# A change to a kernel

A Trainium2 kernel in Tile. Each change is traced through the code before it is run; then its result is given, and at the end why.

## The inputs

From the reference program:

~~~python
D_MODEL = 2048
BATCH = 1
SEQ = 256
DEPTH = 1
CHUNK = 64
N_MEM = 256
MIX_WIDTH = D_MODEL
CONV_CH = MIX_WIDTH // 2
CONV_WIDTH = 31
SGU_CH = MIX_WIDTH - CONV_CH
SGU_GROUPS = 8
SGU_GROUP_DIM = SGU_CH // SGU_GROUPS
GMLP_CHUNK = 128
XA_HEADS = 4
XA_HEAD_DIM = D_MODEL // XA_HEADS
D_FF = 5632
MACARON_SCALE = 0.5
RMS_EPS = 1e-6
LN_EPS = 1e-5
kernel_name = "hybrid_conformer_conv_gmlp_macaron"
_drawn_inputs = setup_inputs
def setup_inputs(seed: int = 0) -> dict:
    key = jax.random.key(seed)
    ks = jax.random.split(key, 32)
    L, D, F = DEPTH, D_MODEL, D_FF
    def nrm(k, shape, fan_in):
        return jax.random.normal(k, shape, jnp.float32) * (fan_in ** -0.5)
    def gain(k, shape):
        return 1.0 + 0.05 * jax.random.normal(k, shape, jnp.float32)
    def bias(k, shape, s=0.02):
        return s * jax.random.normal(k, shape, jnp.float32)
    return {
        "x": jax.random.normal(ks[0], (BATCH, SEQ, D), jnp.float32),
        "mem": jax.random.normal(ks[1], (BATCH, N_MEM, D), jnp.float32),
        "ffn1_norm": gain(ks[2], (L, D)),
        "ffn1_w_in": nrm(ks[3], (L, D, 2 * F), D),
        "ffn1_w_out": nrm(ks[4], (L, F, D), F),
        "mix_norm": gain(ks[5], (L, D)),
        "w_mix_in": nrm(ks[6], (L, D, 2 * CONV_CH + 2 * SGU_CH), D),
        "conv_w": nrm(ks[7], (L, CONV_WIDTH, CONV_CH), CONV_WIDTH),
        "conv_b": bias(ks[8], (L, CONV_CH)),
        "conv_ln_g": gain(ks[9], (L, CONV_CH)),
        "conv_ln_b": bias(ks[10], (L, CONV_CH)),
        "sgu_ln_g": gain(ks[11], (L, SGU_CH)),
        "sgu_ln_b": bias(ks[12], (L, SGU_CH)),
        "sgu_w": nrm(ks[13], (L, SGU_GROUPS, GMLP_CHUNK, GMLP_CHUNK), GMLP_CHUNK),
        "sgu_b": 1.0 + 0.1 * jax.random.normal(ks[14], (L, SGU_GROUPS, GMLP_CHUNK), jnp.float32),
        "out_norm_conv": gain(ks[15], (L, CONV_CH)),
        "out_norm_sgu": gain(ks[16], (L, SGU_CH)),
        "w_mix_out": nrm(ks[17], (L, MIX_WIDTH, D), MIX_WIDTH),
        "xattn_norm": gain(ks[18], (L, D)),
        "mem_norm": gain(ks[19], (L, D)),
        "w_q": nrm(ks[20], (L, D, D), D),
        "w_kv": nrm(ks[21], (L, D, 2 * D), D),
        "w_o": nrm(ks[22], (L, D, D), D),
        "ffn2_norm": gain(ks[23], (L, D)),
        "ffn2_w_in": nrm(ks[24], (L, D, 2 * F), D),
        "ffn2_w_out": nrm(ks[25], (L, F, D), F),
        "final_norm": gain(ks[26], (D,)),
    }
def setup_inputs(seed=0):
    import zlib
    import numpy as np
    out = dict(_drawn_inputs(seed))
    spreads = {}
    factors = {'conv_b': 2.772,
     'conv_ln_b': 5.714,
     'sgu_ln_g': 3.541,
     'sgu_ln_b': 8.0,
     'xattn_norm': 8.0,
     'mem_norm': 8.0,
     'ffn2_norm': 3.941}
    for name, (base, spread) in spreads.items():
        noise = np.random.default_rng([zlib.crc32(name.encode()), seed]).standard_normal(out[name].shape)
        drawn = base * np.exp(spread * noise) if base else spread * noise
        out[name] = __import__('jax').numpy.asarray(drawn.astype(out[name].dtype))
    for name, factor in factors.items():
        out[name] = (out[name] * factor).astype(out[name].dtype)
    return out
~~~

## The kernel

This version passes the check below.

~~~python
from collections import deque
from contextlib import ExitStack
import numpy as np
import concourse.bass as bass
import concourse.tile as tile
from concourse import mybir
from concourse._compat import with_exitstack
from concourse.masks import make_identity
F32 = mybir.dt.float32
F32R = mybir.dt.float32r
AF = mybir.ActivationFunctionType
ALU = mybir.AluOpType
AX = mybir.AxisListType
P = 128
D = 2048
T = 256
M = 256
F = 5632
KD = D // P
KF = F // P
CC = 1024
NCT = CC // P
TAPS = 31
PAD = TAPS - 1
HEADS = 4
HD = D // HEADS
KH = HD // P
RMS_EPS = 1e-6
LN_EPS = 1e-5
SCALE = float(HD) ** -0.5
PV_SIZES = [
    ("ffn1_norm", KD), ("mix_norm", KD), ("xattn_norm", KD), ("mem_norm", KD), ("ffn2_norm", KD),
    ("conv_b", NCT), ("conv_ln_g", NCT), ("conv_ln_b", NCT), ("out_norm_conv", NCT),
    ("out_norm_sgu", NCT), ("conv_w", NCT * TAPS),
]
PV = {}
_at = 0
for _n, _s in PV_SIZES:
    PV[_n] = (_at, _s)
    _at += _s
NPV = _at
def cuts(n, most):
    parts = -(-n // most)
    at, out = 0, []
    for i in range(parts):
        size = n // parts + (i < n % parts)
        out.append((at, size))
        at += size
    return out
@with_exitstack
def layer(ctx: ExitStack, tc: tile.TileContext, a: dict):
    nc = tc.nc
    out = a["out"]
    const = ctx.enter_context(tc.tile_pool(name="const", bufs=1))
    big = ctx.enter_context(tc.tile_pool(name="big", bufs=2))
    wraw = ctx.enter_context(tc.tile_pool(name="wraw", bufs=4))
    whl = ctx.enter_context(tc.tile_pool(name="whl", bufs=3))
    ev = ctx.enter_context(tc.tile_pool(name="ev", bufs=2))
    st = ctx.enter_context(tc.tile_pool(name="st", bufs=1))
    ps = ctx.enter_context(tc.tile_pool(name="ps", bufs=6, space=bass.MemoryType.PSUM))
    pa = ctx.enter_context(tc.tile_pool(name="pa", bufs=2, space=bass.MemoryType.PSUM))
    later = deque()
    budget = [0.0]
    newest = [None]
    def put(cost, *parts):
        later.extend((cost, p) for p in parts)
    def beside(us):
        budget[0] = min(budget[0] + us, us) if later else 0.0
        while later and budget[0] > 0:
            cost, part = later.popleft()
            with tc.issue_after(newest[0].ins):
                part()
            budget[0] -= cost
    def finish():
        while later:
            later.popleft()[1]()
    def weights(src, kk, n, hl=None):
        raw = wraw.tile([P, 1024], F32, name="raw")
        size = kk * n
        nc.sync.dma_start(out=raw[:, :size].rearrange("p (k n) -> p k n", n=n), in_=src)
        if hl is None:
            hl = whl.tile([P, 2, 1024], F32R, name="hl")
        nc.scalar.copy(out=hl[:, 0, :size], in_=raw[:, :size])
        newest[0] = nc.vector.tensor_tensor(
            out=hl[:, 1, :size], in0=raw[:, :size], in1=hl[:, 0, :size].bitcast(F32), op=ALU.subtract
        )
        v = hl[:, :, :size].rearrange("p two (k n) -> p two k n", n=n)
        return v[:, 0], v[:, 1]
    def split(hi, lo, x):
        nc.scalar.copy(out=hi, in_=x)
        nc.vector.tensor_tensor(out=lo, in0=x, in1=hi.bitcast(F32), op=ALU.subtract)
    def product(acc, w_hi, w_lo, x_hl, first, last):
        nc.tensor.matmul(acc, lhsT=w_hi, rhs=x_hl, start=first, stop=False, skip_group_check=True)
        nc.tensor.matmul(acc[:, 0], lhsT=w_lo, rhs=x_hl[:, 0], start=False, stop=last, skip_group_check=True)
    def product_joint(acc, w_hi, w_lo, x_hl, first, last):
        d = acc[:, 0]
        nc.tensor.matmul(d, lhsT=w_hi, rhs=x_hl[:, 0], start=first, stop=False, skip_group_check=True)
        nc.tensor.matmul(d, lhsT=w_hi, rhs=x_hl[:, 1], start=False, stop=False, skip_group_check=True)
        nc.tensor.matmul(d, lhsT=w_lo, rhs=x_hl[:, 0], start=False, stop=last, skip_group_check=True)
    def product_part(acc, w, k0, kk, x_hl, per, first, last, joint=False):
        hi, lo = weights(w[:, k0:k0 + kk, :], kk, P)
        for k in range(kk):
            f, l = first and k == 0, last and k == kk - 1
            (product_joint if joint else product)(acc, hi[:, k], lo[:, k], x_hl(k0 + k), f, l)
        beside(per)
    def gemm_t(w, x_hl, per=0.0, acc=None, ks=None, joint=False):
        return ahead([w], x_hl, per, [acc], ks, joint)[0]
    def ahead(ws, x_hl, per=0.0, accs=None, ks=None, joint=False, end=True):
        started = accs is not None and accs[0] is not None
        if not started:
            accs = [ps.tile([P, 2, 256], F32, name="acc") for _ in ws]
        ks = ks or cuts(ws[0].shape[1], 8)
        for i, (k0, kk) in enumerate(ks):
            for w, acc in zip(ws, accs):
                product_part(acc, w, k0, kk, x_hl, per, i == 0 and not started, end and i == len(ks) - 1, joint)
        return accs
    def gemm_n(w, x_hl, per=0.0):
        acc = [ps.tile([P, 2, 256], F32, name="acc").rearrange("p a b -> p (a b)") for _ in range(2)]
        nk = w.shape[1]
        for k0 in range(0, nk, 2):
            kk = min(2, nk - k0)
            hi, lo = weights(w[:, k0:k0 + kk, :], kk, 512)
            for k in range(kk):
                x = x_hl(k0 + k)
                for t in range(2):
                    s = slice(t * P, (t + 1) * P)
                    nc.tensor.matmul(acc[t], lhsT=x[:, 0, s], rhs=hi[:, k], start=k0 + k == 0, stop=False)
                    nc.tensor.matmul(acc[t], lhsT=x[:, 0, s], rhs=lo[:, k], start=False, stop=False)
                    nc.tensor.matmul(acc[t], lhsT=x[:, 1, s], rhs=hi[:, k], start=False, stop=k0 + k == nk - 1)
            beside(per)
        return acc
    def joined(acc, dst):
        nc.scalar.copy(out=dst, in_=acc[:, 1])
        nc.vector.tensor_tensor(out=dst, in0=dst, in1=acc[:, 0], op=ALU.add)
    ones = const.tile([P, P], F32, name="ones")
    nc.vector.memset(ones, 1.0)
    ident = const.tile([P, P], F32, name="ident")
    make_identity(nc, ident)
    pv = const.tile([P, NPV], F32, name="pv")
    xT = const.tile([P, KD, T], F32, name="xT")
    def col(name, k):
        return pv[:, PV[name][0] + k:PV[name][0] + k + 1]
    def inverse_root(dst, src, scale, eps):
        n = dst.shape[-1]
        v = st.tile([P, n], F32, name=f"rv{n}")
        t = st.tile([P, n], F32, name=f"rt{n}")
        nc.vector.tensor_scalar(out=v, in0=src, scalar1=scale, scalar2=eps, op0=ALU.mult, op1=ALU.add)
        nc.scalar.activation(out=t, in_=v, func=AF.Sqrt)
        nc.vector.reciprocal(out=dst, in_=t)
        nc.vector.tensor_tensor(out=t, in0=dst, in1=dst, op=ALU.mult)
        nc.vector.scalar_tensor_tensor(out=t, in0=t, scalar=-0.5, in1=v, op0=ALU.mult, op1=ALU.mult)
        nc.vector.scalar_tensor_tensor(out=dst, in0=t, scalar=1.5, in1=dst, op0=ALU.add, op1=ALU.mult)
    def square_into(acc, x, first):
        if first:
            nc.scalar.activation(out=acc, in_=x, func=AF.Square)
        else:
            sq = ev.tile([P, T], F32, name="sq")
            nc.scalar.activation(out=sq, in_=x, func=AF.Square)
            nc.vector.tensor_tensor(out=acc, in0=acc, in1=sq, op=ALU.add)
    def over_partitions(acc):
        tot = pa.tile([P, 2, T], F32, name="aux")
        nc.tensor.matmul(tot[:, 0], lhsT=ones, rhs=acc, start=True, stop=True)
        return tot[:, 0]
    def rms_rows(acc, n, name):
        r = st.tile([P, T], F32, name=name)
        inverse_root(r, over_partitions(acc), 1.0 / n, RMS_EPS)
        return r
    def rms_cols(acc, n, name):
        tot = pa.tile([P, 2, T], F32, name="aux")
        for t in range(2):
            nc.tensor.matmul(tot[:, 0, t:t + 1], lhsT=acc[:, t * P:(t + 1) * P], rhs=ones[:, 0:1], start=True, stop=True)
        r = st.tile([P, 2], F32, name=name)
        inverse_root(r, tot[:, 0, 0:2], 1.0 / n, RMS_EPS)
        return r
    def gained(dst, k, x, g):
        nc.scalar.activation(out=dst[:, k, 0], in_=x, func=AF.Copy, scale=g)
        nc.vector.scalar_tensor_tensor(
            out=dst[:, k, 1], in0=x, scalar=g, in1=dst[:, k, 0].bitcast(F32), op0=ALU.mult, op1=ALU.subtract
        )
    def gained_tile(norm):
        return big.tile([P, KD, 2, T], F32R, name="x_hl", tag="S")
    def residual(acc, f, scale, x_hl, norm, ss):
        for half in range(2):
            nc.vector.scalar_tensor_tensor(
                out=xT[:, f], in0=acc[:, half], scalar=scale, in1=xT[:, f], op0=ALU.mult, op1=ALU.add
            )
        gained(x_hl, f, xT[:, f], col(norm, f))
        square_into(ss, xT[:, f], f == 0)
    def swiglu_in(x_hl, root, w_in, hA, hB, first, hold, per):
        waiting = []
        r = None
        for j in range(KF):
            if j == 0:
                accs = first()
            else:
                accs = [gemm_t(w_in[j, i], lambda k: x_hl[:, k], per=per) for i in range(2)]
            waiting.append((j, accs))
            if j < hold:
                continue
            if r is None:
                r = root()
            for i, (gate, up) in waiting:
                tg = ev.tile([P, T], F32, name="tg")
                tu = ev.tile([P, T], F32, name="tu")
                joined(gate, tg)
                nc.vector.tensor_tensor(out=tg, in0=tg, in1=r, op=ALU.mult)
                nc.scalar.activation(out=tg, in_=tg, func=AF.Silu)
                joined(up, tu)
                nc.vector.tensor_tensor(out=tu, in0=tu, in1=r, op=ALU.mult)
                nc.vector.tensor_tensor(out=tu, in0=tu, in1=tg, op=ALU.mult)
                dst = hA[:, i] if i < KD else hB[:, i - KD]
                split(dst[:, 0], dst[:, 1], tu)
            waiting = []
    def h_of(hA, hB):
        return lambda k: hA[:, k] if k < KD else hB[:, k - KD]
    x_hl = gained_tile("ffn1_norm")
    ss = st.tile([P, T], F32, name="ss", bufs=2)
    def first_pair():
        accs = [ps.tile([P, 2, 256], F32, name="acc") for _ in range(2)]
        head = PV["mix_norm"][0]
        for k0 in range(0, KD, 2):
            nc.sync.dma_start(out=xT[:, k0:k0 + 2], in_=a["xT"][:, k0:k0 + 2])
            if k0 == 0:
                nc.scalar.dma_start(out=pv[:, :head], in_=a["pv"][:, :head])
            if k0 == 4:
                nc.scalar.dma_start(out=pv[:, head:], in_=a["pv"][:, head:])
            raw = wraw.tile([P, 1024], F32, name="raw")
            hl = whl.tile([P, 2, 1024], F32R, name="hl")
            nc.sync.dma_start(
                out=raw[:, :512].rearrange("p (g k n) -> p g k n", g=2, k=2),
                in_=a["ffn1_w_in"][0][:, :, k0:k0 + 2, :].rearrange("g p k n -> p g k n"),
            )
            for k in range(k0, k0 + 2):
                gained(x_hl, k, xT[:, k], col("ffn1_norm", k))
            split(hl[:, 0, :512], hl[:, 1, :512], raw[:, :512])
            w = hl[:, :, :512].rearrange("p two (g k n) -> p two g k n", g=2, k=2)
            for k in range(2):
                for g in range(2):
                    product(accs[g], w[:, 0, g, k], w[:, 1, g, k], x_hl[:, k0 + k], k0 + k == 0, k0 + k == KD - 1)
        return accs
    def x_squares(k):
        return lambda: square_into(ss, xT[:, k], k == 0)
    with tc.tile_pool(name="ffn1", bufs=1) as pool:
        hA = big.tile([P, KD, 2, T], F32R, name="hA", tag="S")
        hB = pool.tile([P, KF - KD, 2, T], F32R, name="hB")
        sm = st.tile([P, T], F32, name="sm")
        def memory_squares(c):
            def go():
                raw = wraw.tile([P, 1024], F32, name="raw")
                nc.sync.dma_start(out=raw, in_=a["memT"][:, 4 * c:4 * c + 4].rearrange("p k t -> p (k t)"))
                for k in range(4):
                    square_into(sm, raw[:, k * M:(k + 1) * M], c == 0 and k == 0)
            return go
        put(0.34, *[x_squares(k) for k in range(KD)])
        put(1.4, *[memory_squares(c) for c in range(4)])
        swiglu_in(x_hl, lambda: rms_rows(ss, D, "r_x"), a["ffn1_w_in"], hA, hB, first_pair, 1, 1.4)
        finish()
        r_m = rms_rows(sm, D, "r_m")
        r_mt = rms_cols(sm, D, "r_mt")
        x_hl = gained_tile("mix_norm")
        ss = st.tile([P, T], F32, name="ss", bufs=2)
        for f in range(KD):
            acc = gemm_t(a["ffn1_w_out"][f], h_of(hA, hB))
            residual(acc, f, 0.5, x_hl, "mix_norm", ss)
    with tc.tile_pool(name="mid", bufs=1) as mid:
        kT = mid.tile([P, KD, M], F32, name="kT")
        vv = mid.tile([P, 2, D], F32, name="vv")
        with tc.tile_pool(name="mix", bufs=1) as pool:
            wT = pool.tile([P, NCT, P], F32, name="wT")
            gb = pool.tile([P, 2, CC], F32, name="gb", tag="eight")
            bs = pool.tile([P, NCT, P], F32, name="bs")
            nc.sync.dma_start(out=wT, in_=a["sgu_wT"])
            nc.vector.memset(wT[64:128, :, 0:64], 0.0)
            nc.sync.dma_start(out=gb, in_=a["sgu_ln"].partition_broadcast(P))
            nc.sync.dma_start(out=bs, in_=a["sgu_b"].partition_broadcast(P))
            m_hl = big.tile([P, KD, 2, M], F32R, name="m_hl", tag="S")
            def memory_parts(c):
                def go():
                    raw = wraw.tile([P, 1024], F32, name="raw")
                    nc.sync.dma_start(out=raw, in_=a["memT"][:, 4 * c:4 * c + 4].rearrange("p k t -> p (k t)"))
                    for k in range(4):
                        gained(m_hl, 4 * c + k, raw[:, k * M:(k + 1) * M], col("mem_norm", 4 * c + k))
                return go
            put(1.6, *[memory_parts(c) for c in range(4)])
            y = pool.tile([P, NCT, T], F32, name="y")
            mu = st.tile([P, T], F32, name="mu")
            def tap(j, pad, i, half):
                w = col("conv_w", j * TAPS + i)
                def go():
                    if i == 0:
                        nc.vector.tensor_scalar(
                            out=y[:, j], in0=pad[:, i:i + T], scalar1=w, scalar2=col("conv_b", j),
                            op0=ALU.mult, op1=ALU.add,
                        )
                    elif i == 1:
                        nc.vector.tensor_scalar(out=half, in0=pad[:, i:i + T], scalar1=w, scalar2=None, op0=ALU.mult)
                    else:
                        d = y[:, j] if i % 2 == 0 else half
                        nc.vector.scalar_tensor_tensor(
                            out=d, in0=pad[:, i:i + T], scalar=w, in1=d, op0=ALU.mult, op1=ALU.add
                        )
                return go
            def conv_sum(j, half):
                def go():
                    nc.vector.tensor_tensor(out=y[:, j], in0=y[:, j], in1=half, op=ALU.add)
                    if j == 1:
                        nc.vector.tensor_tensor(out=mu, in0=y[:, 0], in1=y[:, 1], op=ALU.add)
                    elif j > 1:
                        nc.vector.tensor_tensor(out=mu, in0=mu, in1=y[:, j], op=ALU.add)
                return go
            for j in range(NCT):
                ws = [a["w_mix_in"][j], a["w_mix_in"][NCT + j]]
                if j == 0:
                    accs = ahead(ws, lambda k: x_hl[:, k], per=1.0, joint=True)
                    r_x = rms_rows(ss, D, "r_x")
                    r_t = rms_cols(ss, D, "r_t")
                else:
                    accs = [gemm_t(w, lambda k: x_hl[:, k], per=1.0, joint=True) for w in ws]
                tv = ev.tile([P, T], F32, name="tg")
                tg = ev.tile([P, T], F32, name="tu")
                nc.vector.tensor_tensor(out=tg, in0=accs[1][:, 0], in1=r_x, op=ALU.mult)
                nc.scalar.activation(out=tg, in_=tg, func=AF.Sigmoid)
                nc.vector.tensor_tensor(out=tv, in0=accs[0][:, 0], in1=r_x, op=ALU.mult)
                pad = pool.tile([P, PAD + T], F32, name="pad", bufs=6)
                half = pool.tile([P, T], F32, name="half", bufs=2)
                nc.gpsimd.memset(pad[:, 0:PAD], 0.0)
                nc.vector.tensor_tensor(out=pad[:, PAD:], in0=tv, in1=tg, op=ALU.mult)
                put(0.4, *[tap(j, pad, i, half) for i in range(TAPS)])
                put(0.7, conv_sum(j, half))
            c_state = {}
            def conv_mean():
                c_state["mu"] = over_partitions(mu)
            def conv_centre(j):
                def go():
                    nc.vector.scalar_tensor_tensor(
                        out=y[:, j], in0=c_state["mu"], scalar=-1.0 / CC, in1=y[:, j], op0=ALU.mult, op1=ALU.add
                    )
                    if j == 0:
                        c_state["ss"] = st.tile([P, T], F32, name="ss", bufs=2)
                    square_into(c_state["ss"], y[:, j], j == 0)
                return go
            def conv_deviation():
                c_state["r"] = st.tile([P, T], F32, name="r_c")
                inverse_root(c_state["r"], over_partitions(c_state["ss"]), 1.0 / CC, LN_EPS)
            def conv_swish(j):
                def go():
                    nc.vector.tensor_tensor(out=y[:, j], in0=y[:, j], in1=c_state["r"], op=ALU.mult)
                    nc.scalar.activation(
                        out=y[:, j], in_=y[:, j], func=AF.Silu, scale=col("conv_ln_g", j), bias=col("conv_ln_b", j)
                    )
                    if j == 0:
                        c_state["ss"] = st.tile([P, T], F32, name="ss", bufs=2)
                    square_into(c_state["ss"], y[:, j], j == 0)
                return go
            def conv_rms():
                c_state["r"] = rms_rows(c_state["ss"], CC, "r_c")
            def out_parts(j, src, norm, at, r):
                def go():
                    t = ev.tile([P, T], F32, name="tg")
                    nc.vector.scalar_tensor_tensor(
                        out=t, in0=src[:, j], scalar=col(norm, j), in1=r(), op0=ALU.mult, op1=ALU.mult
                    )
                    split(at()[:, 0], at()[:, 1], t)
                return go
            vs = pool.tile([P, 2, CC], F32, name="vs")
            for n in range(2):
                acc = gemm_n(a["w_mix_v"][n], lambda k: x_hl[:, k], per=1.35)
                for t in range(2):
                    nc.scalar.activation(
                        out=vs[:, t, n * 512:(n + 1) * 512], in_=acc[t], func=AF.Gelu, scale=r_t[:, t:t + 1]
                    )
            mv = [st.tile([P, 2], F32, name=f"mv{t}") for t in range(2)]
            def gate_stats(t):
                def go():
                    stats = st.tile([P, 2, 6], F32, name=f"stats{t}")
                    for n in range(2):
                        nc.vector.bn_stats(out=stats[:, n], in_=vs[:, t, n * 512:(n + 1) * 512])
                    nc.vector.bn_aggr(out=mv[t], in_=stats)
                    inverse_root(mv[t][:, 1:2], mv[t][:, 1:2], 1.0, LN_EPS)
                    nc.vector.tensor_scalar(
                        out=mv[t][:, 0:1], in0=mv[t][:, 0:1], scalar1=mv[t][:, 1:2], scalar2=-1.0,
                        op0=ALU.mult, op1=ALU.mult,
                    )
                return go
            def gate_norm(t, n):
                def go():
                    s = slice(n * 512, (n + 1) * 512)
                    v = vs[:, t, s]
                    nc.scalar.activation(out=v, in_=v, func=AF.Identity, scale=mv[t][:, 1:2], bias=mv[t][:, 0:1])
                    nc.vector.tensor_tensor(out=v, in0=v, in1=gb[:, 0, s], op=ALU.mult)
                    nc.vector.tensor_tensor(out=v, in0=v, in1=gb[:, 1, s], op=ALU.add)
                return go
            g_state = {}
            def gate_mix(h):
                def go():
                    if h == 0:
                        g_state["z"] = pool.tile([P, NCT, 2, P], F32, name="z", tag="eight")
                    acc = pa.tile([P, 2, T], F32, name="aux")
                    for n in range(2):
                        nc.tensor.matmul(
                            acc[:, 0, n * P:(n + 1) * P], lhsT=vs[:, n, h * P:(h + 1) * P], rhs=wT[:, h],
                            start=True, stop=True,
                        )
                    nc.vector.tensor_tensor(
                        out=g_state["z"][:, h], in0=acc[:, 0].rearrange("p (n i) -> p n i", n=2),
                        in1=bs[:, h].unsqueeze(1).broadcast_to([P, 2, P]), op=ALU.add,
                    )
                return go
            gate = [(1.4, gate_stats(t)) for t in range(2)]
            gate += [(1.2, gate_norm(t, n)) for t in range(2) for n in range(2)]
            gate += [(0.4, gate_mix(h)) for h in range(NCT)]
            later.extendleft(reversed(gate))
            put(0.0, conv_mean)
            put(0.75, *[conv_centre(j) for j in range(NCT)])
            put(3.2, conv_deviation)
            swishes = [conv_swish(j) for j in range(NCT)]
            conv_swish_0 = swishes[0]
            put(0.7, *swishes)
            put(3.2, conv_rms)
            print("Qk",len(later),sum(c for c,_ in later))
            for f in range(KD):
                acc = gemm_t(a["w_k"][f], lambda k: m_hl[:, k], per=1.3, joint=True)
                nc.scalar.copy(out=kT[:, f], in_=acc[:, 0])
            sg = st.tile([P, T], F32, name="sg")
            for j in range(NCT):
                tu = ev.tile([P, T], F32, name="tu")
                acc = gemm_t(a["w_mix_in"][2 * NCT + j], lambda k: x_hl[:, k], per=0.9, joint=True)
                nc.vector.tensor_tensor(out=tu, in0=acc[:, 0], in1=r_x, op=ALU.mult)
                nc.scalar.activation(out=tu, in_=tu, func=AF.Gelu)
                z = g_state["z"][:, j].rearrange("p n i -> p (n i)")
                nc.vector.tensor_tensor(out=z, in0=z, in1=tu, op=ALU.mult)
                square_into(sg, z, j == 0)
            y_hl = big.tile([P, KD, 2, T], F32R, name="y_hl", tag="S")
            def gate_rms():
                g_state["r"] = rms_rows(sg, CC, "r_g")
            zf = g_state["z"].rearrange("p j n i -> p j (n i)")
            at = [part for _, part in later].index(conv_swish_0)
            for i, item in enumerate([(3.2, gate_rms)] + [
                (0.75, out_parts(j, zf, "out_norm_sgu", lambda j=j: y_hl[:, NCT + j], lambda: g_state["r"]))
                for j in range(NCT)
            ]):
                later.insert(at + 2 * i, item)
            put(0.75, *[
                out_parts(j, y, "out_norm_conv", lambda j=j: y_hl[:, j], lambda: c_state["r"]) for j in range(NCT)
            ])
            print("Qv",len(later),sum(c for c,_ in later))
            for h in range(HEADS):
                acc = gemm_n(a["w_v"][h], lambda k: m_hl[:, k], per=1.6)
                for t in range(2):
                    nc.scalar.activation(
                        out=vv[:, t, h * HD:(h + 1) * HD], in_=acc[t], func=AF.Copy, scale=r_mt[:, t:t + 1]
                    )
            print("Q",len(later),sum(c for c,_ in later))
            ws = [a["w_mix_out"][f] for f in range(3)]
            accs = ahead(ws, lambda k: y_hl[:, k], per=1.3, ks=[(8, 8)], end=False)
            finish()
            x_hl = gained_tile("xattn_norm")
            ss = st.tile([P, T], F32, name="ss", bufs=2)
            for f in range(KD):
                if f < 3:
                    acc = gemm_t(a["w_mix_out"][f], lambda k: y_hl[:, k], acc=accs[f], ks=[(0, 8)])
                else:
                    acc = gemm_t(a["w_mix_out"][f], lambda k: y_hl[:, k])
                residual(acc, f, 1.0, x_hl, "xattn_norm", ss)
        with tc.tile_pool(name="attn", bufs=1) as pool:
            o_hl = big.tile([P, KD, 2, T], F32R, name="o_hl", tag="S")
            def query(q_hl, d, acc):
                t = ev.tile([P, T], F32, name="tg")
                joined(acc, t)
                split(q_hl[:, d, 0], q_hl[:, d, 1], t)
            def queries(h, between=None):
                q_hl = pool.tile([P, KH, 2, T], F32R, name="q_hl", bufs=2)
                if h == 0:
                    accs = ahead([a["w_q"][d] for d in range(2)], lambda k: x_hl[:, k])
                    for d in range(2):
                        query(q_hl, d, accs[d])
                for d in range(2 if h == 0 else 0, KH):
                    query(q_hl, d, gemm_t(a["w_q"][h * KH + d], lambda k: x_hl[:, k]))
                    if d == KH - 2 and between is not None:
                        between()
                return q_hl
            def probabilities(h, q_hl):
                k_hl = pool.tile([P, KH, 2, M], F32R, name="k_hl")
                split(k_hl[:, :, 0], k_hl[:, :, 1], kT[:, h * KH:(h + 1) * KH])
                pr = []
                for t in range(2):
                    acc = pa.tile([P, 2, M], F32, name="aux")
                    s = slice(t * P, (t + 1) * P)
                    for d in range(KH):
                        product(acc, q_hl[:, d, 0, s], q_hl[:, d, 1, s], k_hl[:, d], d == 0, d == KH - 1)
                    e = pool.tile([P, M], F32, name="e", bufs=4)
                    joined(acc, e)
                    nc.vector.tensor_tensor(out=e, in0=e, in1=r_m, op=ALU.mult)
                    mx = st.tile([P, 1], F32, name="mx", bufs=2)
                    sm = st.tile([P, 1], F32, name="sum", bufs=2)
                    nc.vector.reduce_max(out=mx, in_=e, axis=AX.X)
                    nc.vector.tensor_scalar(
                        out=mx, in0=mx, scalar1=r_t[:, t:t + 1], scalar2=-1.0, op0=ALU.mult, op1=ALU.mult
                    )
                    nc.scalar.activation(out=e, in_=e, func=AF.Exp, scale=r_t[:, t:t + 1], bias=mx, accum_out=sm)
                    nc.vector.reciprocal(out=sm, in_=sm)
                    nc.vector.tensor_scalar(out=e, in0=e, scalar1=sm, scalar2=None, op0=ALU.mult)
                    pr.append(e)
                return pr
            def turned(h, pr):
                p_hl = pool.tile([P, 2, 2, T], F32R, name="p_hl")
                for m in range(2):
                    tp = pa.tile([P, 2, T], F32, name="aux")
                    for t in range(2):
                        nc.tensor.transpose(
                            out=tp[:, 0, t * P:(t + 1) * P], in_=pr[t][:, m * P:(m + 1) * P], identity=ident
                        )
                    split(p_hl[:, m, 0], p_hl[:, m, 1], tp[:, 0])
                v_hl = pool.tile([P, 2, 2, HD], F32R, name="v_hl")
                split(v_hl[:, 0], v_hl[:, 1], vv[:, :, h * HD:(h + 1) * HD])
                return p_hl, v_hl
            def attend(h, p_hl, v_hl):
                for d in range(KH):
                    acc = ps.tile([P, 2, 256], F32, name="acc")
                    c = slice(d * P, (d + 1) * P)
                    for m in range(2):
                        product(acc, v_hl[:, 0, m, c], v_hl[:, 1, m, c], p_hl[:, m], m == 0, m == 1)
                    t = ev.tile([P, T], F32, name="tu")
                    joined(acc, t)
                    split(o_hl[:, h * KH + d, 0], o_hl[:, h * KH + d, 1], t)
            state = {}
            def turn_now(h):
                def go():
                    state["v"] = turned(h, state["p"])
                return go
            def o_of(k):
                return o_hl[:, k]
            q = queries(0)
            r_t = rms_cols(ss, D, "r_t")
            nc.vector.tensor_scalar(out=r_t, in0=r_t, scalar1=SCALE, scalar2=None, op0=ALU.mult)
            q_next = queries(1)
            state["p"] = probabilities(0, q)
            for h in range(2):
                q, q_next = q_next, queries(h + 2, turn_now(h))
                state["p"] = probabilities(h + 1, q)
                attend(h, *state["v"])
            accs = [ps.tile([P, 2, 256], F32, name="acc") for _ in range(3)]
            product_part(accs[0], a["w_o"][0], 0, 8, o_of, 0.0, True, False)
            turn_now(2)()
            product_part(accs[1], a["w_o"][1], 0, 8, o_of, 0.0, True, False)
            state["p"] = probabilities(3, q_next)
            attend(2, *state["v"])
            product_part(accs[2], a["w_o"][2], 0, 8, o_of, 0.0, True, False)
            product_part(accs[0], a["w_o"][0], 8, 4, o_of, 0.0, False, False)
            turn_now(3)()
            product_part(accs[1], a["w_o"][1], 8, 4, o_of, 0.0, False, False)
            product_part(accs[2], a["w_o"][2], 8, 4, o_of, 0.0, False, False)
            attend(3, *state["v"])
            x_hl = gained_tile("ffn2_norm")
            ss = st.tile([P, T], F32, name="ss", bufs=2)
            for f in range(KD):
                if f < 3:
                    acc = gemm_t(a["w_o"][f], o_of, acc=accs[f], ks=[(12, 4)])
                else:
                    acc = gemm_t(a["w_o"][f], o_of)
                residual(acc, f, 1.0, x_hl, "ffn2_norm", ss)
    with tc.tile_pool(name="ffn2", bufs=1) as pool:
        hA = big.tile([P, KD, 2, T], F32R, name="hA", tag="S")
        hB = pool.tile([P, KF - KD, 2, T], F32R, name="hB")
        x2 = pool.tile([P, 2, D], F32, name="x2")
        gf = pool.tile([P, D], F32, name="gf")
        nc.sync.dma_start(out=gf, in_=a["final_norm"].partition_broadcast(P))
        def turn(t, c):
            def go():
                tp = pa.tile([P, 2, T], F32, name="aux").rearrange("p a b -> p (a b)")
                for i in range(4):
                    nc.tensor.transpose(
                        out=tp[:, i * P:(i + 1) * P], in_=xT[:, 4 * c + i, t * P:(t + 1) * P], identity=ident
                    )
                nc.vector.tensor_copy(out=x2[:, t, c * 512:(c + 1) * 512], in_=tp)
            return go
        put(0.6, *[turn(t, c) for c in range(4) for t in range(2)])
        swiglu_in(
            x_hl, lambda: rms_rows(ss, D, "r_x"), a["ffn2_w_in"], hA, hB,
            lambda: ahead([a["ffn2_w_in"][0, i] for i in range(2)], lambda k: x_hl[:, k]), 0, 0.3,
        )
        finish()
        h = h_of(hA, hB)
        sums = st.tile([P, 2, 4], F32, name="sums")
        def add_up(t, s, acc, i):
            nc.vector.scalar_tensor_tensor(
                out=x2[:, t, s], in0=acc, scalar=0.5, in1=x2[:, t, s], op0=ALU.mult, op1=ALU.add
            )
            sq = pool.tile([P, 512], F32, name="sq2")
            nc.scalar.activation(
                out=sq, in_=x2[:, t, s], func=AF.Square, accum_out=sums[:, t, i:i + 1]
            )
            nc.vector.tensor_tensor(out=x2[:, t, s], in0=x2[:, t, s], in1=gf[:, s], op=ALU.mult)
        def give(t, parts):
            r = st.tile([P, 1], F32, name=f"r_f{t}")
            nc.vector.reduce_sum(out=r, in_=sums[:, t], axis=AX.X)
            inverse_root(r, r, 1.0 / D, RMS_EPS)
            for i, (at, size) in enumerate(cuts(D, D // parts)):
                s = slice(at, at + size)
                if i == parts - 1:
                    nc.scalar.activation(out=x2[:, t, s], in_=x2[:, t, s], func=AF.Copy, scale=r)
                    nc.scalar.dma_start(out=out[t * P:(t + 1) * P, s], in_=x2[:, t, s])
                else:
                    nc.vector.tensor_scalar(out=x2[:, t, s], in0=x2[:, t, s], scalar1=r, scalar2=None, op0=ALU.mult)
                    nc.sync.dma_start(out=out[t * P:(t + 1) * P, s], in_=x2[:, t, s])
        for n in range(3):
            acc = gemm_n(a["ffn2_w_out"][n], h)
            for t in range(2):
                add_up(t, slice(n * 512, (n + 1) * 512), acc[t], n)
        nc.scalar.activation(out=st.tile([P, 1], F32, name="warm"), in_=ones[:, 0:1], func=AF.Sqrt)
        w = a["ffn2_w_out"][3]
        acc = [ps.tile([P, 2, 256], F32, name="acc").rearrange("p a b -> p (a b)") for _ in range(2)]
        parts = cuts(KF, 2)
        held = big.tile([P, 4, 2, 1024], F32R, name="held", tag="S")
        kept = []
        def by_token(t, k0, hi, lo):
            for k in range(2):
                x = h(k0 + k)[:, :, t * P:(t + 1) * P]
                first, last = k0 + k == 0, k0 + k == KF - 1
                nc.tensor.matmul(acc[t], lhsT=x[:, 0], rhs=hi[:, k], start=first, stop=False)
                nc.tensor.matmul(acc[t], lhsT=x[:, 0], rhs=lo[:, k], start=False, stop=False)
                nc.tensor.matmul(acc[t], lhsT=x[:, 1], rhs=hi[:, k], start=False, stop=last)
        for i, (k0, kk) in enumerate(parts):
            left = len(parts) - i
            hi, lo = weights(w[:, k0:k0 + kk, :], kk, 512, held[:, left - 1] if left <= 4 else None)
            by_token(0, k0, hi, lo)
            if left > 4:
                by_token(1, k0, hi, lo)
            else:
                kept.append((k0, hi, lo))
        add_up(0, slice(1536, 2048), acc[0], 3)
        give(0, 2)
        for k0, hi, lo in kept:
            by_token(1, k0, hi, lo)
        add_up(1, slice(1536, 2048), acc[1], 3)
        give(1, 4)
def _by_feature(x):
    return np.ascontiguousarray(x.T.reshape(-1, P, x.shape[0]).transpose(1, 0, 2))
def _tiled(w, n):
    k, cols = w.shape
    return np.ascontiguousarray(w.reshape(k // P, P, cols // n, n).transpose(2, 1, 0, 3))
def _laid_out(v):
    g = {k: np.asarray(x) for k, x in v.items()}
    a = {"xT": _by_feature(g["x"][0]), "memT": _by_feature(g["mem"][0])}
    cols = []
    for name, size in PV_SIZES:
        x = g[name][0]
        if name == "conv_w":
            cols.append(x.reshape(TAPS, NCT, P).transpose(2, 1, 0).reshape(P, NCT * TAPS))
        else:
            cols.append(x.reshape(size, P).T)
    a["pv"] = np.ascontiguousarray(np.concatenate(cols, axis=1))
    w = g["ffn1_w_in"][0].reshape(KD, P, 2, KF, P)
    a["ffn1_w_in"] = np.ascontiguousarray(w.transpose(3, 2, 1, 0, 4))
    w = g["ffn2_w_in"][0].reshape(KD, P, 2, KF, P)
    a["ffn2_w_in"] = np.ascontiguousarray(w.transpose(3, 2, 1, 0, 4))
    a["ffn1_w_out"] = _tiled(g["ffn1_w_out"][0], P)
    a["ffn2_w_out"] = _tiled(g["ffn2_w_out"][0], 512)
    a["w_mix_in"] = _tiled(g["w_mix_in"][0][:, :3 * CC], P)
    a["w_mix_v"] = _tiled(g["w_mix_in"][0][:, 3 * CC:], 512)
    a["w_mix_out"] = _tiled(g["w_mix_out"][0], P)
    a["w_q"] = _tiled(g["w_q"][0], P)
    a["w_k"] = _tiled(g["w_kv"][0][:, :D], P)
    a["w_v"] = _tiled(g["w_kv"][0][:, D:], 512)
    a["w_o"] = _tiled(g["w_o"][0], P)
    a["sgu_wT"] = np.ascontiguousarray(g["sgu_w"][0].transpose(2, 0, 1))
    a["sgu_ln"] = np.ascontiguousarray(np.stack([g["sgu_ln_g"][0], g["sgu_ln_b"][0]]))
    a["sgu_b"] = np.ascontiguousarray(g["sgu_b"][0])
    a["final_norm"] = np.ascontiguousarray(g["final_norm"])
    return a
def kernel(**inputs):
    import concourse.bacc as bacc
    from concourse.bass_utils import run_bass_kernel_spmd
    nc = bacc.Bacc("TRN2", target_bir_lowering=False, num_devices=1, dynamic_dma_scratch_size=1024)
    arrays, aps = {}, {}
    for name, x in _laid_out(inputs).items():
        arrays[f"in_{name}"] = x
        aps[name] = nc.dram_tensor(f"in_{name}", x.shape, mybir.dt.from_np(x.dtype), kind="ExternalInput").ap()
    aps["out"] = nc.dram_tensor("out_0", (T, D), F32, kind="ExternalOutput").ap()
    with tile.TileContext(nc, schedule_with_timeline_sim=True) as tc:
        layer(tc, aps)
    r = run_bass_kernel_spmd(nc, [arrays], core_ids=[0])
    return r.results[0]["out_0"].reshape(1, T, D)
~~~

## The check

Each version is built for the chip and then run in the instruction-level simulator with its race detector on. The run must end, and the outputs must be finite and agree with the reference within bounds. A version can fail by a data race, a semaphore race, a deadlock, NaN or inf, wrong values, a read of memory that it has not written, or a refusal by the build. The simulator fills memory that was never written with NaN and refuses most reads of bytes that still belong to an earlier tile. Tile gives a tile its slot at its first write; tiles of one tag take their slots in the order in which the code first writes them, while other ready work may be reordered; a deadlock over slots is found when the kernel is built.

## Change 1, to the kernel above

~~~diff
--- before.py
+++ after.py
@@ -150,13 +150,13 @@
         nc.vector.tensor_tensor(out=t, in0=dst, in1=dst, op=ALU.mult)
         nc.vector.scalar_tensor_tensor(out=t, in0=t, scalar=-0.5, in1=v, op0=ALU.mult, op1=ALU.mult)
         nc.vector.scalar_tensor_tensor(out=dst, in0=t, scalar=1.5, in1=dst, op0=ALU.add, op1=ALU.mult)
-    def square_into(acc, x, first):
+    def square_into(acc, x, first, adder=None):
         if first:
             nc.scalar.activation(out=acc, in_=x, func=AF.Square)
         else:
             sq = ev.tile([P, T], F32, name="sq")
             nc.scalar.activation(out=sq, in_=x, func=AF.Square)
-            nc.vector.tensor_tensor(out=acc, in0=acc, in1=sq, op=ALU.add)
+            (adder or nc.vector).tensor_tensor(out=acc, in0=acc, in1=sq, op=ALU.add)
     def over_partitions(acc):
         tot = pa.tile([P, 2, T], F32, name="aux")
         nc.tensor.matmul(tot[:, 0], lhsT=ones, rhs=acc, start=True, stop=True)
@@ -239,7 +239,7 @@
                     product(accs[g], w[:, 0, g, k], w[:, 1, g, k], x_hl[:, k0 + k], k0 + k == 0, k0 + k == KD - 1)
         return accs
     def x_squares(k):
-        return lambda: square_into(ss, xT[:, k], k == 0)
+        return lambda: square_into(ss, xT[:, k], k == 0, nc.gpsimd)
     with tc.tile_pool(name="ffn1", bufs=1) as pool:
         hA = big.tile([P, KD, 2, T], F32R, name="hA", tag="S")
         hB = pool.tile([P, KF - KD, 2, T], F32R, name="hB")
@@ -269,10 +269,14 @@
             wT = pool.tile([P, NCT, P], F32, name="wT")
             gb = pool.tile([P, 2, CC], F32, name="gb", tag="eight")
             bs = pool.tile([P, NCT, P], F32, name="bs")
-            nc.sync.dma_start(out=wT, in_=a["sgu_wT"])
-            nc.vector.memset(wT[64:128, :, 0:64], 0.0)
-            nc.sync.dma_start(out=gb, in_=a["sgu_ln"].partition_broadcast(P))
-            nc.sync.dma_start(out=bs, in_=a["sgu_b"].partition_broadcast(P))
+            def load_gate(i):
+                if i == 0:
+                    nc.sync.dma_start(out=wT, in_=a["sgu_wT"])
+                    nc.gpsimd.memset(wT[64:128, :, 0:64], 0.0)
+                elif i == 1:
+                    nc.sync.dma_start(out=bs, in_=a["sgu_b"].partition_broadcast(P))
+                else:
+                    nc.sync.dma_start(out=gb[:, i - 2], in_=a["sgu_ln"][i - 2].partition_broadcast(P))
             m_hl = big.tile([P, KD, 2, M], F32R, name="m_hl", tag="S")
             def memory_parts(c):
                 def go():
@@ -281,7 +285,6 @@
                     for k in range(4):
                         gained(m_hl, 4 * c + k, raw[:, k * M:(k + 1) * M], col("mem_norm", 4 * c + k))
                 return go
-            put(1.6, *[memory_parts(c) for c in range(4)])
             y = pool.tile([P, NCT, T], F32, name="y")
             mu = st.tile([P, T], F32, name="mu")
             def tap(j, pad, i, half):
@@ -327,6 +330,9 @@
                 nc.vector.tensor_tensor(out=pad[:, PAD:], in0=tv, in1=tg, op=ALU.mult)
                 put(0.4, *[tap(j, pad, i, half) for i in range(TAPS)])
                 put(0.7, conv_sum(j, half))
+                if j < 4:
+                    load_gate(j)
+                    later.appendleft((1.6, memory_parts(j)))
             c_state = {}
             def conv_mean():
                 c_state["mu"] = over_partitions(mu)
~~~

### Trace

**Step 1. The diff, in order.**
- `square_into` gains `adder`; the add into `acc` may run on GpSimd. SBUF `acc` and `sq` (tag `sq`, 2 slots).
- `x_squares` passes `nc.gpsimd`; accumulator `ss`, [128,256] fp32.
- Gate loads move into `load_gate(i)`: `wT`, `bs`, `gb` (tag `eight`, 1 slot). The `wT` memset moves to GpSimd, and `gb` is loaded in two halves.
- `put(1.6, memory_parts...)` before the mix loop is removed.
- At the end of mix iterations 0 to 3, `load_gate(j)` runs and `memory_parts(j)` goes to the front of `later`. This touches `m_hl` (tag `S`), `raw`, and the pace of every queued part.

**Step 2. GpSimd add.** Operands are `ss` and `sq`, both fp32 in SBUF; `x` is `xT`. No PSUM operand appears, so the Trainium skill's ban on GpSimd touching PSUM ("PSUM") is not met. `ss` is first written by the ScalarE Square at k=0, then 15 adds follow. Each core works on its own 16 partitions, and writer, reader and accumulator share those partitions. ScalarE to GpSimd to TensorE crossings are tile accesses, for which Tile generates the waits. `issue_after` gives edges only on the VectorE engine of `newest[0]`, so the GpSimd adds merely lose that ordering hint.

**Step 3. Are all 16 squares traced before `root()`?** At j=1 of `swiglu_in`, four `beside(1.4)` calls run. Cost 0.34 each: 5 pops leave -0.30, 4 leave -0.26, 4 leave -0.22, and the last call has room for 4 where 3 remain. All 16 precede `rms_rows(ss, ...)`. Costs are unchanged by the edit.

**Step 4. Gate loads.** j=0 runs the `wT` DMA, then `nc.gpsimd.memset(wT[64:128, :, 0:64], 0.0)`. The two overlap in one tile and that write-after-write is tracked. j=1 loads `bs`; j=2 and j=3 load `gb[:, 0]` and `gb[:, 1]`. Shapes: `a["sgu_ln"][i - 2]` is [1024], broadcast to [128,1024], and `gb[:, i-2]` is [128,1024]; the `final_norm` load has the same form. First readers are `gate_norm` and `gate_mix`, put in the queue after both `gemm_n` calls of the V part. `z` takes the `eight` slot only after the four `gate_norm` readers, which are queued ahead of it. Every byte has its writer first.

**Step 5. `m_hl` chunks.** After j=0 the front is `memory_parts(0)`, popped by the first `beside` of j=1. Likewise 1 at j=2, 2 at j=3, 3 at j=4. Chunk c writes k=4c..4c+3, so all 16 rows are written before `w_k` reads `m_hl[:, k]`. Tag `S` order stays mix `x_hl`, `m_hl`, `y_hl`; `m_hl` needs `hA` released, whose last readers are in the earlier `ffn1_w_out` loop.

**Step 6. Budget lost at j=0.** The queue is now empty during j=0, so `budget[0]` becomes 0.0 and 4 µs of supply vanish. Do later reads still find their parts traced? While the queue holds something no supply is lost, since each `while` ends at or below zero. Supply: conv 7·4=28, V 2·8·1.35=21.6, `w_k` 32·1.3=41.6, gate loop 16·0.9=14.4, `w_v` 32·1.6=51.2.
- Before the `index(conv_swish_0)` call: supply 105.6. Cost ahead of that part: 6.4+104.8+10.8+6.0+3.2=131.2. It is still queued, so `index` finds it.
- `g_state["z"]` before the gate loop: gate parts sit in front, cost 10.8 against 41.6. Present and complete.
- `ahead(..., ks=[(8, 8)])` reads `y_hl[:, 8..15]` at once. The last SGU `out_parts` is preceded by 131.2+3.2+5.6+5.25=145.25. Supply is 156.8, so it is popped with 11.5 to spare. The conv halves are written by the time `finish()` returns, before `ks=[(0, 8)]` reads them.

**Step 7. `pad`, 6 slots, 8 tiles.** Tile 6 reuses tile 0's slot: by iteration 6 supply is 24, less 6.4 = 17.6, above 13.1, so tile 0's taps are all traced. Tile 7 needs tile 1 released. Old supply 32 exceeded the 31.5 ahead of tile 1's last tap, so all its taps were traced first. New supply is 28, leaving 21.6 for conv parts; tile 0 takes 13.1, and 8.5 buys about 22 of tile 1's 31 taps. The other nine are traced in the first `gemm_n`, after `pad` 7's memset and product. Is this a cycle?

**Step 8. Following that wait.** `pad` 7's write waits for nine taps of tile 1. Those read `pad` 1, `y[:, 1]` and its `half`, whose slot depends on `conv_sum(0)`, already traced. Their `issue_after` edge points at the subtract in `weights` of `gemm_n`. That needs `raw` and `hl` slots, the `hl` ones freed by matmuls into `acc`; there are six `acc` slots. The j=7 accumulators are read into `tv` and `tg`, whose two-slot tags need only iteration 5's product into `pad` 5. The `gemm_n` accumulators drain through Gelu into `vs`. None of these needs `pad` 7. No later `pad` tile exists. The first held tile of tag `tu` comes in the gate loop, which no tile-1 tap needs. The taps are thus ready work that may be scheduled ahead of the held product, so the dependence graph has no cycle. The margin has nonetheless gone: this now relies on reordering around a held slot.

**Step 9. GpSimd neighbours.** The `wT` memset waits on its DMA and delays the `pad` memsets behind it, but that DMA waits on space freed by the `ffn1` pool. No `pad` product is upstream of it.

**Step 10. Weighing.** Data order, shapes and engine rules hold. The riskiest new access is the write of `pad` tile 7 before nine reads of tile 1 are traced; it is closed by those taps depending only on `weights`' subtract, `pad` 1, `y`, `half` and `pv`. The other tight place, `ks=[(8, 8)]`, has 11.5 in hand. The forecast is a pass, with deadlock over the `pad` slot as the main alternative.

Verdict before the run: it passes the check (chance of passing: 77 in 100).

### Result

The version passed the check.

## Why change 1 passed

A near version read memory that it had not written, or went out of bounds:

~~~text
RuntimeError: Attempt to read data for sbuf tensor m_hl_6632 (id: 720) accessed memory that's potentially conflicting with
  - hA_93 (line 244, id: 12)
~~~

From that version to this one:

~~~diff
--- before.py
+++ after.py
@@ -333,5 +333,5 @@
                 if j < 4:
                     load_gate(j)
-                    put(1.6, memory_parts(j))
+                    later.appendleft((1.6, memory_parts(j)))
             c_state = {}
             def conv_mean():
~~~

The riskiest place is the fourth chunk of `m_hl`. The `w_k` products read `m_hl[:, k]` for all 16 rows, and a row is written only once its `memory_parts` call leaves `later`. The line `later.appendleft((1.6, memory_parts(j)))` puts each chunk in front, so the next mix iteration pops it, chunk 3 at j=4.

In the near version `put(1.6, memory_parts(j))` queued chunk 3 behind four columns of taps and sums (4·13.1 = 52.4) and three chunks (4.8), 57.2 in all. The supply before `w_k` is 28 + 21.6 = 49.6, and the gate parts then go in front as well. Rows 12 to 15 are therefore read in the first `w_k` product before their writes are traced. Tag `S` has two slots, so `m_hl` follows `hA` in its slot, and the message names exactly that pair. The rule comes from the code (queue order and budget) and the stated check on bytes of an earlier tile.

On a chip. No chip run of this version is shown, and a pass in the simulator leaves that open.

The trace in hindsight. The forecast was right. Step 5 decided it: front insertion gets all 16 rows written before `w_k`. It did not size what placement at the back would cost.

One side fact in step 8 is false: "its `half`, whose slot depends on `conv_sum(0)`". With `bufs=2`, column 1's `half` is the second tile and takes a fresh slot; the argument survives.

The other sums recount: 131.2, 145.25 against 156.8, and nine taps of `pad` tile 1 left untraced. Step 8 rested on the scheduler moving ready taps past the held write of `pad` tile 7; the pass settles that no slot deadlock arises here.

To carry over. When deferred writes move within a cost-budgeted queue, add up the cost ahead of the last write and compare it with the budget supplied before its first direct reader, counting parts inserted in front and supply lost while the queue is empty.
